# A change to a kernel

A Trainium2 kernel in raw Bass. Each change is traced through the code before it is run; then its result is given, and at the end why.

## The inputs

From the reference program:

~~~python
D_MODEL = 1024
BATCH = 1
SEQ = 256
DEPTH = 2
N_MIXERS = 2
D_FF = 2816
HG_HEADS = 8
HG_KEY = D_MODEL // HG_HEADS
HG_VAL = D_MODEL // HG_HEADS
HG_CHUNK = 64
FOX_HEADS = 16
FOX_HEAD_DIM = D_MODEL // FOX_HEADS
Q_BLOCK = 128
N_HG_LAYERS = (DEPTH + 1) // 2
N_FOX_LAYERS = DEPTH // 2
EPS = 1e-6
MASK_VALUE = -1e30
MIN_GATE = 1e-30
DEPTH_2 = 1
CHUNK = 64
SB_HEADS = 8
SB_HEAD_DIM = 64
SB_WIDTH = SB_HEADS * SB_HEAD_DIM
DA_HEADS = 4
DA_HEAD_DIM = 64
DA_V_DIM = 2 * DA_HEAD_DIM
DA_QK_WIDTH = DA_HEADS * 2 * DA_HEAD_DIM
DA_V_WIDTH = DA_HEADS * DA_V_DIM
N_SUB = 3
NEG = -1e30
IN_SIZES = (SB_WIDTH, SB_WIDTH, SB_WIDTH, DA_QK_WIDTH, DA_QK_WIDTH, DA_V_WIDTH, D_MODEL, D_MODEL)
IN_WIDTH = sum(IN_SIZES)
IN_SPLITS = tuple(int(v) for v in np.cumsum(IN_SIZES)[:-1])
_drawn_inputs = setup_inputs
def setup_inputs(seed=0):
    out = dict(first_inputs(seed))
    for name, value in second_inputs(seed + 1).items():
        if name != "x":
            out[name + "_2"] = value
    return out
def setup_inputs(seed=0):
    import zlib
    import numpy as np
    out = dict(_drawn_inputs(seed))
    spreads = {}
    factors = {'fox_q_norm_g': 7.245,
     'fox_k_norm_g': 8.0,
     'b_ada_2': 4.715,
     'da_lambda_q1_2': 40.574,
     'da_lambda_k1_2': 64.0,
     'da_lambda_q2_2': 2.96,
     'da_subln_2': 12.908}
    for name, (base, spread) in spreads.items():
        noise = np.random.default_rng([zlib.crc32(name.encode()), seed]).standard_normal(out[name].shape)
        drawn = base * np.exp(spread * noise) if base else spread * noise
        out[name] = __import__('jax').numpy.asarray(drawn.astype(out[name].dtype))
    for name, factor in factors.items():
        out[name] = (out[name] * factor).astype(out[name].dtype)
    return out
~~~

## The kernel

This version passes the check below. Parts that the changes do not touch are left out, as marked.

~~~python
import math
from contextlib import ExitStack
import numpy as np
import concourse.bass as bass
import concourse.mybir as mybir
from concourse.alu_op_type import AluOpType as ALU
F32 = mybir.dt.float32
F32R = mybir.dt.float32r
U8 = mybir.dt.uint8
ACT = mybir.ActivationFunctionType
AX_X = mybir.AxisListType.X
P = 128
T = 256
TILES = T // P
D = 1024
KD = D // P
F = 2816
FC = 256
NF = F // FC
COLS = 512
HALF = D // COLS
SLOT = 4 * COLS
SLOTS = 4
# ... lines 24 to 27 left out
DA_H, DA_D, DA_V = 4, 64, 128
# ... lines 29 to 39 left out
TM_IN = 5120
# ... lines 41 to 65 left out
    def __init__(self, kind, chunks, filled, seen, name, turned=None, norm=None):
        self.kind, self.chunks, self.filled = kind, chunks, tuple(filled)
        self.ffn, self.kept = seen["ffn"], seen["kept"]
        self.result = seen["result"]
        self.name, self.turned, self.norm = name, turned, norm
def plan():
    filled, stages = [0] * SLOTS, []
    seen = {"ffn": 0, "kept": 0, "result": 0}
    def add(kind, chunks, **more):
# ... lines 75 to 79 left out
        else:
            for s in range(SLOTS):
# ... lines 82 to 86 left out
    add("ffn", NF, name="ffn", turned=0, norm=0)
    add("in", 8, name="hg_in", turned=1, norm=1)
    add("out", 2, name="hg_out", turned=2)
    add("ffn", NF, name="ffn", turned=3, norm=2)
    add("ffn", NF, name="ffn", turned=4, norm=3)
    add("in", 8, name="fox_in", turned=5, norm=4)
    add("out", 2, name="fox_out", turned=6)
    add("ffn", NF, name="ffn", turned=7, norm=5)
    add("ffn", NF, name="ffn", turned=8, norm=6)
    add("in", 10, name="tm_in", turned=9, norm=7)
    add("branch", 4, name="branch")
    add("out", 2, name="tm_out", turned=10)
    add("ffn", NF, name="ffn", turned=11, norm=8)
    return stages
class InOrder:
    def __init__(self, engine, sem):
        self.engine, self.sem, self.n = engine, sem, 0
    def mark(self, instruction):
        self.n += 1
        instruction.then_inc(self.sem, 1)
    def wait(self):
        self.engine.wait_ge(self.sem, self.n)
    def __call__(self, instruction):
        self.mark(instruction)
        self.wait()
def positive(n):
    return not isinstance(n, int) or n > 0
def build(nc, a, out):
# ... lines 115 to 117 left out
    with ctx:
# ... lines 119 to 123 left out
        actT_hi = sb("actT_hi", [P, KD, T], F32R)
        actT_lo = sb("actT_lo", [P, KD, T], F32R)
        raw = sb("raw", [P, SLOTS, SLOT])
        w_hi = sb("w_hi", [P, SLOTS, SLOT], F32R)
        w_lo = sb("w_lo", [P, SLOTS, SLOT], F32R)
        gate = sb("gate", [P, TILES, FC])
        hidden = sb("hidden", [P, TILES, FC])
# ... lines 131 to 147 left out
        ps = ctx.enter_context(nc.psum_tensor("ps", [P, 8, COLS], F32))
# ... lines 149 to 168 left out
        d_max, d_nmax, d_sum, d_rinv = (small[:, 400 + 16 * i:416 + 16 * i].rearrange("p (h n) -> p h n", h=DA_H)
                                        for i in range(4))
        d_ss, d_std, d_rstd = (small[:, 464 + 8 * i:472 + 8 * i] for i in range(3))
        def region(at, *shape):
            n = math.prod(shape)
            r = arena[:, at:at + n]
            if len(shape) == 2:
                return r.rearrange("p (a b) -> p a b", a=shape[0])
            if len(shape) == 3:
                return r.rearrange("p (a b c) -> p a b c", a=shape[0], b=shape[1])
            return r
        xn = region(0, TILES, D)
        junk = region(2048, TILES, D)
        gate_diag = region(4096, KD, P)
        gate_row = region(16384, D)
        rows_a, rows_b = region(0, P), region(128, P)
        ada_acc = region(12288, ADA_W)
        ada_raw = region(12288 + ADA_W, 2, KD, ADA_U)
        hg_p = region(0, TILES, 4 * D)
        hg_g0, hg_g1 = region(0, 2048), region(4096, 2048)
        hg_qT, hg_kT, hg_b = region(8192, 2048), region(10240, 2048), region(12288, 2048)
        hg_sc = region(14336, TILES, HG_H, P)
        hg_sc_flat = region(14336, 2048)
        levels_raw = region(14336, len(LEVELS) * P)
        levels = hidden.rearrange("p t f -> p (t f)")[:, 0:len(LEVELS) * P // 4].bitcast(U8)
# ... lines 194 to 196 left out
        hg_cross = region(16384, HG_H, P)
        hg_o = region(4096, TILES, D)
        fx_p = region(0, TILES, 4 * D)
        fx_sq = region(8192, TILES, 2 * D)
        fx_qT, fx_kT = region(8192, KD, T), region(10240, KD, T)
        fx_s = [region(0, 1536), region(4096, 1536)]
        fx_negc = hT_lo[:, 0, :]
        fx_pick = hT_lo[:, 1, 0:FOX_H]
        tm_p = region(0, TILES, TM_IN)
        tm_qaT, tm_kaT, tm_qdT, tm_kdT = (region(10240 + 1024 * i, 4, T) for i in range(4))
        tm_bias = region(14336, DA_H, P + T)
        tm_r = [0, 1536, 5120, 6656]
        tm_yd = region(0, TILES, DA_H * DA_V)
        raw_loaded = [sem(f"raw_loaded{s}") for s in range(SLOTS)]
        hi_ready = [sem(f"hi_ready{s}") for s in range(SLOTS)]
        lo_ready = [sem(f"lo_ready{s}") for s in range(SLOTS)]
        split_used = [sem(f"split_used{s}") for s in range(SLOTS)]
# ... lines 214 to 226 left out
        turned = sem("turned")
        actT_hi_ready, actT_ready = sem("actT_hi_ready"), sem("actT_ready")
        up0_done = sem("up0_done")
        gate_ready, hidden_ready = sem("gate_ready"), sem("hidden_ready")
# ... lines 231 to 236 left out
        act_step, dve_step, pool_step = sem("act_step"), sem("dve_step"), sem("pool_step")
# ... lines 238 to 258 left out
        da_scored, da_max, da_exp, da_p, da_pT, da_pT_ready, da_y = (sem(n) for n in (
            "da_scored", "da_max", "da_exp", "da_p", "da_pT", "da_pT_ready", "da_y"))
        yd_sq, yd_mean, yd_std, yd_normed, yd_turned, yd_hi, yd_ready, tm_gates = (sem(n) for n in (
            "yd_sq", "yd_mean", "yd_std", "yd_normed", "yd_turned", "yd_hi", "yd_ready", "tm_gates"))
        tm_gd_kept = sem("tm_gd_kept")
# ... lines 264 to 277 left out
        def acc(half, t):
            return ps[:, HALF * t + half, :]
        def turned_bank(b):
            return ps[:, b, :].rearrange("p (k t) -> p k t", k=4), slice(4 * (b % 2), 4 * (b % 2) + 4), \
                slice((b // 2) * P, (b // 2 + 1) * P)
        def result_done(engine, st, t):
            if t == 0:
                engine.wait_ge(result0_done, st.result + 1)
            else:
                engine.wait_ge(split_used[3], st.filled[3] + (2 if st.kind == "ffn" else 1))
# ... lines 288 to 291 left out
        following = {id(st): nxt for st, nxt in zip(stages, stages[1:] + [None])}
# ... lines 293 to 296 left out
        def _(sp):
            def free(s, n):
                if positive(n):
                    sp.wait_ge(lo_ready[s], n)
            def up_weights(st, c):
                w_gate, w_up, _ = ffn_w[st.ffn]
                for half, (s, n) in enumerate((first_slot(st, c), (1, st.filled[1] + c))):
                    free(s, n)
                    to = raw[:, s, :].rearrange("p (k n) -> p k n", k=4)
                    ks = slice(4 * half, 4 * half + 4)
                    nc.sync.dma_start(to[:, :, 0:FC], w_gate[:, ks, bass.ds(c * FC, FC)]).then_inc(raw_loaded[s], 16)
                    nc.sync.dma_start(to[:, :, FC:COLS], w_up[:, ks, bass.ds(c * FC, FC)]).then_inc(raw_loaded[s], 16)
# ... lines 309 to 314 left out
            def proj_pair(st, i):
                for s in range(SLOTS):
# ... lines 317 to 319 left out
                    for part in range(2):
                        ks = slice(k + 2 * part, k + 2 * part + 2)
                        nc.sync.dma_start(to[:, 2 * part:2 * part + 2, :],
                                          proj_w[st.name][:, ks, bass.ds(c * COLS, COLS)]).then_inc(raw_loaded[s], 16)
# ... lines 324 to 326 left out
            for st in stages:
# ... lines 328 to 339 left out
                elif st.kind == "branch":
                    for s in range(SLOTS):
                        free(s, st.filled[s])
                        to = raw[:, s, :].rearrange("p (k n) -> p k n", k=4)
                        n = slice(COLS * (s // 2), COLS * (s // 2) + COLS)
                        for part in range(2):
                            ks = slice(2 * part, 2 * part + 2)
# ... lines 347 to 357 left out
        def _(pool):
            step = InOrder(pool, pool_step)
            nc.gpsimd.memset(eps_col, EPS).then_inc(eps_ready, 1)
            def split_lo(s, n):
                pool.wait_ge(hi_ready[s], n + 1)
                nc.gpsimd.tensor_tensor(w_lo[:, s, :], raw[:, s, :], w_hi[:, s, :].bitcast(F32), ALU.subtract)\
                    .then_inc(lo_ready[s], 1)
# ... lines 365 to 379 left out
            pool.wait_ge(turned, 4 * (by_name["hg_out"].turned + 1))
# ... lines 381 to 408 left out
                        ada_unit(piece, i, s)
                        ada_load(piece, 2 * i + 2 + s, s)
                for s in range(2):
                    ada_unit(piece, ADA_N // 2 - 1, s)
# ... lines 413 to 419 stand in the diff
            def three(to, hi, lo, whi, wlo, start, stop):
                nc.tensor.matmul(to, hi, whi, start=start, stop=False, skip_group_check=True)
                nc.tensor.matmul(to, hi, wlo, start=False, stop=False, skip_group_check=True)
                return nc.tensor.matmul(to, lo, whi, start=False, stop=stop, skip_group_check=True)
            def turn_tile(st, src, t):
                pe.wait_ge(src_ready, 2 * st.turned + t + 1)
                for k in range(KD):
                    last = nc.tensor.transpose(ps[:, 2 * t + k // 4, (k % 4) * P:(k % 4 + 1) * P],
                                               src[:, t, k * P:(k + 1) * P], ident)
                    if k % 4 == 3:
                        last.then_inc(turned, 1)
            def turn_next(st, t):
                nxt = following[id(st)]
                if nxt is not None and nxt.norm is not None:
                    turn_tile(nxt, xn, t)
            def tile_product(st, to, b, t, between=None):
                tok = slice(t * P, (t + 1) * P)
                for k in range(KD):
                    s, w = 2 * b + k // 4, slice((k % 4) * COLS, (k % 4 + 1) * COLS)
                    if k == KD - 2 and between is not None:
                        between()
                    if k % 4 == 0:
                        pe.wait_ge(actT_ready, 4 * st.turned + 2 * t + k // 4 + 1)
                        pe.wait_ge(lo_ready[s], st.filled[s] + 1)
                    last = three(to, actT_hi[:, k, tok], actT_lo[:, k, tok], w_hi[:, s, w], w_lo[:, s, w],
                                 k == 0, k == KD - 1)
                    if k % 4 == 3 and t == TILES - 1:
                        last.then_inc(split_used[s], 1)
# ... lines 448 to 455 left out
                if st.norm >= 6:
                    pe.wait_ge(gate_row_ready, st.norm - 6 + 1)
                if st.norm in (3, 4, 6):
                    ada_reduce({3: 0, 4: 1, 6: 2}[st.norm])
# ... lines 460 to 470 stand in the diff
                            tok = slice(t * P, (t + 1) * P)
                            last = three(ps[:, UP_BANK + t, :], actT_hi[:, k, tok], actT_lo[:, k, tok],
                                         w_hi[:, slot, w], w_lo[:, slot, w], k == 0, k == KD - 1)
                        if s == 1 and t == 0:
                            last.then_inc(up0_done, 1)
                    last.then_inc(split_used[slot], 1)
                def turn_hidden(c):
                    pe.wait_ge(hidden_ready, 2 * (n + c + 1))
                    for f in range(2):
                        for t in range(TILES):
                            last = nc.tensor.transpose(ps[:, HT_BANK, f * T + t * P:f * T + (t + 1) * P],
                                                       hidden[:, t, f * P:(f + 1) * P], ident)
                    last.then_inc(hT_turned, 1)
                def turn_hidden_tile(c, t):
                    pe.wait_ge(hidden_ready, 2 * (n + c) + t + 1)
                    for f in range(2):
                        last = nc.tensor.transpose(ps[:, HT_BANK + t, f * P:(f + 1) * P], hidden[:, t, f * P:(f + 1) * P],
                                                   ident)
                    last.then_inc(hT_turned, 1)
                def down(c, start):
                    pe.wait_ge(hT_ready, st.ffn * (NF - 1) + c + 1)
                    pe.wait_ge(lo_ready[2], filled[2] + c + 1)
# ... lines 493 to 495 left out
                    last.then_inc(split_used[2], 1)
                def down_half(s, f, t, start=False, stop=False, hi=hT_hi, lo=hT_lo, at=0):
                    tok = slice((t - at) * P, (t - at + 1) * P)
                    for half in range(HALF):
                        w = slice(f * D + half * COLS, f * D + (half + 1) * COLS)
                        last = three(acc(half, t), hi[:, f, tok], lo[:, f, tok], w_hi[:, s, w], w_lo[:, s, w], start, stop)
                    return last
                if n:
                    pe.wait_ge(hidden_ready, 2 * n)
# ... lines 505 to 521 left out
                pe.wait_ge(lo_ready[2], filled[2] + NF - 1)
                pe.wait_ge(lo_ready[3], filled[3] + 2)
                for t in range(TILES):
# ... lines 525 to 528 left out
                    else:
                        last.then_inc(split_used[2], 1)
# ... lines 531 to 533 left out
                    last.then_inc(split_used[3] if t else result0_done, 1)
                turn_next(st, 0)
            def proj(st):
                filled = st.filled
                def chunk(i, b):
# ... lines 539 to 541 left out
                    for s in (2 * b, 2 * b + 1):
                        pe.wait_ge(lo_ready[s], filled[s] + i + 1)
                        for t in range(TILES):
                            tok = slice(t * P, (t + 1) * P)
                            for kk in range(4):
                                k = 4 * (s % 2) + kk
                                w = slice(kk * COLS, (kk + 1) * COLS)
                                last = three(acc(b, t), actT_hi[:, k, tok], actT_lo[:, k, tok],
                                             w_hi[:, s, w], w_lo[:, s, w], k == 0, k == KD - 1)
                            if s % 2 and t == 0:
                                last.then_inc(proj0_done, 1)
                        last.then_inc(split_used[s], 1)
# ... lines 554 to 560 left out
            def gate_part(st, b, half, t, to):
                s, n = 2 * b + half, st.chunks // 2
                tok = slice(t * P, (t + 1) * P)
                pe.wait_ge(lo_ready[s], st.filled[s] + n)
                for kk in range(4):
                    k, w = 4 * half + kk, slice(kk * COLS, (kk + 1) * COLS)
                    last = three(to, actT_hi[:, k, tok], actT_lo[:, k, tok], w_hi[:, s, w], w_lo[:, s, w],
                                 k == 0, k == KD - 1)
                if t == TILES - 1:
                    last.then_inc(split_used[s], 1)
                elif half:
                    last.then_inc(gates0_done, 1)
            def gate_chunk(st, b):
                for half in range(2):
                    for t in range(TILES):
                        gate_part(st, b, half, t, acc(b, t))
# ... lines 577 to 652 left out
            def fox(st):
# ... lines 654 to 657 left out
                for t in range(TILES):
                    to = ps[:, SMALL_BANK, t * FOX_H:(t + 1) * FOX_H]
                    tok = slice(t * P, (t + 1) * P)
# ... lines 661 to 732 left out
                for half in range(2):
                    gate_part(st, 1, half, 1, acc(1, 1))
# ... lines 735 to 740 left out
            def token_mixer(st):
# ... lines 742 to 747 left out
                for n, at in enumerate(starts):
                    for k in range(4):
                        for t in range(TILES):
                            last = nc.tensor.transpose(
                                ps[:, 2 * n + k // 2, (k % 2) * T + t * P:(k % 2) * T + (t + 1) * P],
                                tm_p[:, t, at + k * P:at + (k + 1) * P], ident)
# ... lines 754 to 756 left out
                def sb_scores(j):
                    if j >= 2:
                        pe.wait_ge(sb_w, 2 * (j - 1))
                    for hh in range(2):
                        rows = slice(64 * hh, 64 * hh + 64)
# ... lines 762 to 767 left out
                def sb_suffix(j):
                    pe.wait_ge(sb_soft, j + 1)
                    soft = region(tm_r[2 * (j % 2) + 1], 2, P + T)
                    for hh in range(2):
                        z = ps[:, 2 * (j % 2) + hh, :]
                        for to, m, k in ((slice(0, T), "neg_suffix", slice(0, T)), (slice(P, T), "neg_ones", slice(T, T + P)),
                                         (slice(T, T + P), "neg_suffix", slice(T, T + P))):
# ... lines 775 to 777 left out
                def sb_weigh(j):
                    pe.wait_ge(sb_w, 2 * (j + 1))
                    w = region(tm_r[2 * (j % 2)], 2, P + T)
                    for hh in range(2):
                        h = 2 * j + hh
                        v = [tm_p[:, k, 1024 + h * SB_D:1024 + (h + 1) * SB_D] for k in range(TILES)]
# ... lines 784 to 788 left out
                parts = [(b, half, t) for b in range(2) for t in range(TILES) for half in range(2)]
                def gates(n):
                    for _ in range(n):
                        b, half, t = parts.pop(0)
                        if b and not half and not t:
                            pe.wait_ge(tm_gd_kept, 2)
                        gate_part(st, b, half, t, ps[:, 6 + t, :])
# ... lines 796 to 806 left out
                def da_scores(h):
                    if h >= 2:
                        pe.wait_ge(da_max, h - 1)
                    b = 2 * (h % 2)
                    for sub in range(2):
                        rows = slice(64 * sub, 64 * sub + 64)
                        nc.tensor.matmul(ps[:, b + sub, 0:P], tm_qdT[rows, h, 0:P], tm_kdT[rows, h, 0:P],
                                         start=True, stop=True)
                        last = nc.tensor.matmul(ps[:, b + sub, P:P + T], tm_qdT[rows, h, P:T], tm_kdT[rows, h, :],
                                                start=True, stop=True)
                    last.then_inc(da_scored, 1)
                def da_turn(h):
# ... lines 819 to 821 left out
                    if h == 0:
                        pe.wait_ge(tm_gd_kept, 4)
                    p = region(tm_r[2 * (h % 2)], 2, P + T)
# ... lines 825 to 827 left out
                def da_weigh(h):
                    pe.wait_ge(da_pT_ready, h + 1)
                    pT = region(tm_r[2 * (h % 2) + 1], 3, P)
                    v = [tm_p[:, k, 2560 + h * DA_V:2560 + (h + 1) * DA_V] for k in range(TILES)]
                    to = [ps[:, 4 + t, h * DA_V:(h + 1) * DA_V] for t in range(TILES)]
                    nc.tensor.matmul(to[0], pT[:, 0, :], v[0], start=True, stop=True)
                    nc.tensor.matmul(to[1], pT[:, 1, :], v[0], start=True, stop=False)
# ... lines 835 to 864 stand in the diff
            nc.tensor.transpose(ps[:, SMALL_BANK, P:P + 72], rows_b[0:72, :], ident[0:72, 0:72]).then_inc(cols_turned, 1)
            for st in stages:
                if st.norm == 0:
                    turn_tile(st, xn, 0)
# ... lines 869 to 881 left out
                else:
                    out_proj(st, {"hg_out": hg_o, "fox_out": fx_p[:, :, 2 * D:3 * D], "tm_out": tm_p[:, :, 3072:4096]}[st.name])
        @block.scalar
        def _(act):
            step = InOrder(act, act_step)
            def split_hi(s, n):
                act.wait_ge(raw_loaded[s], 32 * (n + 1))
                if positive(n):
                    act.wait_ge(split_used[s], n)
                nc.scalar.copy(w_hi[:, s, :], raw[:, s, :]).then_inc(hi_ready[s], 1)
            def turn(st, b):
                act.wait_ge(turned, 4 * st.turned + b + 1)
                src, ks, tok = turned_bank(b)
                if st.name == "hg_out":
                    last = nc.scalar.activation(actT_hi[:, ks, tok], src, ACT.Copy, scale=hg_g_col)
                elif st.norm is None:
                    last = nc.scalar.copy(actT_hi[:, ks, tok], src)
                else:
                    for kk in range(4):
                        k = ks.start + kk
                        if st.norm < 6:
                            last = nc.scalar.activation(actT_hi[:, k, tok], src[:, kk, :], ACT.Copy,
                                                        scale=norm_cols[:, st.norm * KD + k:st.norm * KD + k + 1])
                        else:
                            i = st.norm - 6
                            if b == kk == 0:
                                act.wait_ge(mod_ready, i + 1)
                            last = nc.scalar.activation(actT_hi[:, k, tok], src[:, kk, :], ACT.Identity,
# ... lines 910 to 920 left out
            def post(st, t):
# ... lines 922 to 925 left out
                nc.scalar.activation(junk[:, t, :].rearrange("p (h n) -> p h n", h=HALF), ps[:, HALF * t:HALF * t + HALF, :],
# ... lines 927 to 930 left out
            def load_sqrt():
                nc.scalar.activation(sqrt_col, eps_col, ACT.Sqrt).then_inc(sqrt_loaded, 1)
            def second_chunk(st):
                if st.kind == "ffn":
                    split_hi(3, st.filled[3])
# ... lines 936 to 948 left out
            def after_out(st, nxt):
                for t in range(TILES):
# ... lines 951 to 953 left out
                    for b in range(2):
                        if t == 0:
                            split_hi(b, nxt.filled[b])
# ... lines 957 to 959 left out
            def wide(st):
                if st.norm >= 6:
                    act.wait_ge(gate_wide, st.norm - 6 + 1)
                    act.wait_ge(ada_summed, ADA_N * 3)
                    nc.scalar.copy(gate_row.rearrange("p (h n) -> p h n", h=HALF), ps[:, HT_BANK:HT_BANK + 2, :])\
                        .then_inc(gate_row_ready, 1)
            def ffn(st):
                filled, n = st.filled, st.ffn * NF
                def turned_hi(c):
                    act.wait_ge(hT_turned, st.ffn * (NF + 1) + c + 1)
                    nc.scalar.copy(hT_hi[:, :, :], ps[:, HT_BANK, :].rearrange("p (f t) -> p f t", f=2)).then_inc(hT_hi_ready, 1)
                def silu(c):
                    act.wait_ge(up0_done, n + c + 1)
# ... lines 973 to 980 stand in the diff
                    turned_hi(c - 1)
                    split_hi(0, filled[0] + c)
                    silu(c)
                    split_hi(1, filled[1] + c + 1)
                split_hi(2, filled[2] + NF - 2)
                turned_hi(NF - 2)
                split_hi(3, filled[3] + 1)
                silu(NF - 1)
# ... lines 989 to 995 left out
                nxt = following[id(st)]
                if nxt is not None:
                    split_hi(0, nxt.filled[0])
                    split_hi(1, nxt.filled[1])
                load_sqrt()
                last_hi(1)
            def proj(st, keep):
                filled = st.filled
                def pair(i):
                    for b in range(2):
                        for s in ((2, 3), (0, 1))[b]:
                            split_hi(s, filled[s] + i + b)
                        act.wait_ge(proj0_done, st.kept + 2 * i + b + 1)
                        nc.scalar.copy(keep[:, 0, bass.ds((2 * i + b) * COLS, COLS)], acc(b, 0)).then_inc(kept0, 1)
# ... lines 1010 to 1014 left out
            def split_gate_weights(st):
                for s in (2, 3):
                    split_hi(s, st.filled[s] + st.chunks // 2 - 1)
            def gates(st, b, t, keep, func, bank, ready):
                if t == 0:
                    act.wait_ge(gates0_done, 2 * ("hg_in", "fox_in", "tm_in").index(st.name) + b + 1)
                else:
                    act.wait_ge(split_used[2 * b + 1], st.filled[2 * b + 1] + st.chunks // 2)
                at = (st.chunks - 2 + b) * COLS
                nc.scalar.activation(keep[:, t, at:at + COLS], bank(b, t), func).then_inc(ready, 1)
            def hgrn(st):
                for b in range(4):
                    act.wait_ge(hg_turned, b + 1)
                    nc.scalar.activation(hg_qT[:, b * COLS:(b + 1) * COLS], ps[:, b, :], ACT.Silu).then_inc(hg_q, 1)
                act.wait_ge(hg_turned, 8)
                for b in range(4):
                    at = slice(b * COLS, (b + 1) * COLS)
                    nc.scalar.activation(hg_g0[:, at], ps[:, 4 + b, :], ACT.Sigmoid).then_inc(hg_sig, 1)
                    nc.scalar.activation(hg_kT[:, at], ps[:, 4 + b, :], ACT.Sigmoid, scale=-1.0).then_inc(hg_k, 1)
# ... lines 1034 to 1039 left out
                nxt = following[id(st)]
                for n in range(len(LEVELS)):
# ... lines 1042 to 1044 left out
                    if 2 <= n < 2 + SLOTS:
                        split_hi(n - 2, nxt.filled[n - 2])
                load_sqrt()
# ... lines 1048 to 1051 left out
                for t in range(TILES):
                    act.wait_ge(hg_mean, t + 1)
                    n = slice(t * HG_H, (t + 1) * HG_H)
# ... lines 1055 to 1057 left out
            def fox(st):
# ... lines 1059 to 1071 left out
                for b, t in ((0, 0), (0, 1), (1, 0)):
                    gates(st, b, t, fx_p, ACT.Sigmoid, acc, fx_gate)
# ... lines 1074 to 1077 left out
                def weights(g):
                    s = fx_s[g % 2]
                    act.wait_ge(fx_max, g + 1)
                    for i in range(8):
                        qb, hh = i // 4, i % 4
                        at = slice(512 + hh * T, 512 + (hh + 1) * T) if qb else slice(hh * P, (hh + 1) * P)
# ... lines 1084 to 1086 left out
                gates(st, 1, 1, fx_p, ACT.Sigmoid, acc, fx_gate)
                weights(0)
                weights(1)
                nxt = following[id(st)]
                for g in range(4):
                    act.wait_ge(fx_pT, g + 1)
                    nc.scalar.copy(fx_s[g % 2][:, 0:COLS], ps[:, 3, :]).then_inc(fx_pT_act, 1)
                    split_hi(g, nxt.filled[g])
# ... lines 1095 to 1098 left out
            def token_mixer(st):
# ... lines 1100 to 1105 left out
                def softplus(j):
                    e = region(tm_r[2 * (j % 2)], 2, P + T)
# ... lines 1108 to 1113 left out
                def weights(j):
                    w = region(tm_r[2 * (j % 2)], 2, P + T)
# ... lines 1116 to 1119 left out
                def keep_gates(b):
                    for t in range(TILES):
                        gates(st, b, t, tm_p, ACT.Copy, lambda b, t: ps[:, 6 + t, :], tm_gd_kept)
                nxt = following[id(st)]
# ... lines 1124 to 1133 left out
                for b in range(2):
                    act.wait_ge(sb_y, 2 * b + 2)
                    nc.scalar.copy(actT_hi[:, 2 * b:2 * b + 2, :], ps[:, 4 + b, :].rearrange("p (k t) -> p k t", k=2))\
                        .then_inc(ya_hi, 1)
                def da_weights(h):
                    p = region(tm_r[2 * (h % 2)], 2, P + T)
                    act.wait_ge(da_max, h + 1)
                    for qb, at in ((0, slice(0, P)), (1, slice(P, P + T))):
                        for sub in range(2):
                            i = 2 * qb + sub
# ... lines 1144 to 1174 stand in the diff
                         (a["norm_pre_2"].rearrange("l i (k p) -> (l i k) p", p=P), 24),
                         (a["norm_post_2"].rearrange("l i (k p) -> (l i k) p", p=P), 24),
                         (a["c_2"].rearrange("b (k p) -> (b k) p", p=P), KD),
                         (a["hg_lb_logits"].rearrange("l (k p) -> (l k) p", p=P), HG_H), (a["hg_out_norm_g"], 1)):
# ... lines 1179 to 1193 left out
            load_sqrt()
# ... lines 1195 to 1203 left out
            for st in stages:
                nxt = following[id(st)]
# ... lines 1206 to 1214 left out
                elif st.name == "tm_in":
                    proj(st, tm_p)
                    token_mixer(st)
                elif st.kind == "branch":
                    split_hi(0, nxt.filled[0])
                    split_hi(1, nxt.filled[1])
                    for t in range(TILES):
                        turn(nxt, 2 * t)
                        turn(nxt, 2 * t + 1)
                        split_hi(2 + t, nxt.filled[2 + t])
                else:
                    load_sqrt()
                    after_out(st, nxt)
        @block.vector
        def _(dve):
            step = InOrder(dve, dve_step)
            def split_lo(s, n):
                dve.wait_ge(hi_ready[s], n + 1)
                nc.vector.tensor_tensor(w_lo[:, s, :], raw[:, s, :], w_hi[:, s, :].bitcast(F32), ALU.subtract)\
                    .then_inc(lo_ready[s], 1)
            def turn(st, b):
                dve.wait_ge(actT_hi_ready, 4 * st.turned + b + 1)
                src, ks, tok = turned_bank(b)
                lo, hi = actT_lo[:, ks, tok], actT_hi[:, ks, tok].bitcast(F32)
# ... lines 1239 to 1242 left out
                elif st.norm < 6:
                    for kk in range(4):
                        k = ks.start + kk
                        last = nc.vector.scalar_tensor_tensor(lo[:, kk, :], src[:, kk, :],
                                                              norm_cols[:, st.norm * KD + k:st.norm * KD + k + 1],
                                                              hi[:, kk, :], ALU.mult, ALU.subtract)
                else:
                    i = st.norm - 6
                    if b >= 2:
                        dve.wait_ge(actT_ready, 4 * st.turned + b - 1)
                    whole = (hidden, gate)[b % 2].rearrange("p t f -> p (t f)").rearrange("p (k t) -> p k t", k=4)
                    for kk in range(4):
                        k = ks.start + kk
                        step.mark(nc.vector.tensor_scalar(whole[:, kk, :], src[:, kk, :], mod_scale[:, i, k:k + 1],
                                                          modc[:, i, 0, k:k + 1], ALU.mult, ALU.add))
                    step.wait()
                    last = nc.vector.tensor_tensor(lo, whole, hi, ALU.subtract)
                last.then_inc(actT_ready, 1)
            def norm(st, t):
                dve.wait_ge(stds, 2 * st.norm + t + 1)
                step(nc.vector.reciprocal(n_rstd[:, t:t + 1], n_std[:, t:t + 1]))
                nc.vector.tensor_scalar(xn[:, t, :], x[:, t, :], n_rstd[:, t:t + 1], None, ALU.mult).then_inc(src_ready, 1)
            def diagonal_gate(st):
                if st.norm >= 6:
                    i = st.norm - 6
                    dve.wait_ge(mod_ready, i + 1)
                    nc.vector.tensor_tensor(gate_diag, ident.unsqueeze(1).to_broadcast([P, KD, P]),
                                            mod_gate[:, i, :].unsqueeze(2).to_broadcast([P, KD, P]), ALU.mult)\
                        .then_inc(diag_ready, 1)
            def modulation(st):
                n = st.norm
                if n in (3, 4, 6):
# ... lines 1275 to 1283 left out
            def residual(st, t):
                if st.result < 6:
                    result_done(dve, st, t)
                    for half in range(HALF):
                        at = x[:, t, half * COLS:(half + 1) * COLS]
                        last = nc.vector.scalar_tensor_tensor(at, acc(half, t), 1.0 if st.kind == "out" else 0.5, at,
                                                              ALU.mult, ALU.add)
                        if half == 0:
                            step.mark(last)
                    step.wait()
                    last.then_inc(x_ready, 1)
                else:
                    dve.wait_ge(post_std, 2 * (st.result - 6) + t + 1)
                    step(nc.vector.reciprocal(n_rstd[:, 2 + t:3 + t], n_std[:, 2 + t:3 + t]))
                    for half in range(HALF):
                        at = slice(half * COLS, (half + 1) * COLS)
                        step.mark(nc.vector.scalar_tensor_tensor(xn[:, t, at], acc(half, t), n_rstd[:, 2 + t:3 + t],
# ... lines 1301 to 1338 left out
            def ffn(st):
# ... lines 1340 to 1344 left out
                def product(c):
                    for t in range(TILES):
                        dve.wait_ge(gate_ready, 2 * (n + c) + t + 1)
                        nc.vector.tensor_tensor(hidden[:, t, :], gate[:, t, :], ps[:, UP_BANK + t, FC:COLS], ALU.mult)\
                            .then_inc(hidden_ready, 1)
# ... lines 1350 to 1363 left out
                nxt = following[id(st)]
# ... lines 1365 to 1370 left out
            def proj(st, keep):
                filled = st.filled
                def pair(i):
                    for b in range(2):
                        for s in ((2, 3), (0, 1))[b]:
                            split_lo(s, filled[s] + i + b)
                        dve.wait_ge(split_used[2 * b + 1], filled[2 * b + 1] + i + 1)
                        nc.vector.tensor_copy(keep[:, 1, bass.ds((2 * i + b) * COLS, COLS)], acc(b, 1)).then_inc(kept1, 1)
# ... lines 1379 to 1477 left out
            def fox(st):
# ... lines 1479 to 1508 left out
                def masked_max(g):
# ... lines 1510 to 1513 left out
                    s0 = s[:, 0:COLS].rearrange("p (h n) -> p h n", h=4)
                    s1 = s[:, COLS:1536].rearrange("p (h n) -> p h n", h=4)
                    step.mark(nc.vector.tensor_tensor(s0, ps[:, 0, :].rearrange("p (h n) -> p h n", h=4),
                                                      C["causal_add"].unsqueeze(1).to_broadcast([P, 4, P]), ALU.add))
                    step.mark(nc.vector.tensor_tensor(s1.rearrange("p (b h) n -> p b h n", b=2),
# ... lines 1519 to 1522 left out
                    step.mark(nc.vector.tensor_reduce(m[:, 0:4], s0, AX_X, ALU.max))
                    step.mark(nc.vector.tensor_reduce(m[:, 4:8], s1, AX_X, ALU.max))
# ... lines 1525 to 1528 left out
                for g in range(4):
                    dve.wait_ge(fx_pT, g + 1)
                    nc.vector.tensor_copy(fx_s[g % 2][:, COLS:1536].rearrange("p (b n) -> p b n", b=2), ps[:, 4:6, :])\
# ... lines 1532 to 1538 left out
                    for t in range(TILES):
# ... lines 1540 to 1544 left out
                        if t == 0:
                            step.mark(last)
                    last.then_inc(fx_o, 1)
                    split_lo(g, following[id(st)].filled[g])
# ... lines 1549 to 1556 left out
            def token_mixer(st):
# ... lines 1558 to 1567 left out
                def softplus(j):
                    e, soft = region(tm_r[2 * (j % 2)], 2, P + T), region(tm_r[2 * (j % 2) + 1], 2, P + T)
# ... lines 1570 to 1574 left out
                def mask(j):
                    dve.wait_ge(sb_sum, j + 1)
                    nc.vector.tensor_tensor(diagonal(region(tm_r[2 * (j % 2)], 2, P + T)), diagonal(scores(j)),
# ... lines 1578 to 1583 left out
                for b in range(2):
                    dve.wait_ge(ya_hi, b + 1)
                    nc.vector.tensor_tensor(actT_lo[:, 2 * b:2 * b + 2, :], ps[:, 4 + b, :].rearrange("p (k t) -> p k t", k=2),
                                            actT_hi[:, 2 * b:2 * b + 2, :].bitcast(F32), ALU.subtract).then_inc(ya_ready, 1)
                def biased_max(h):
                    b = 2 * (h % 2)
                    p = region(tm_r[2 * (h % 2)], 2, P + T)
                    dve.wait_ge(da_scored, h + 1)
                    if h >= 2:
                        dve.wait_ge(da_pT, h - 1)
                    step(nc.vector.tensor_tensor(p, ps[:, b:b + 2, 0:P + T], tm_bias[:, h, :].unsqueeze(1).to_broadcast([P, 2, P + T]),
                                                 ALU.add))
                    step.mark(nc.vector.tensor_reduce(d_max[:, h, 0:2], p[:, :, 0:P], AX_X, ALU.max))
                    step.mark(nc.vector.tensor_reduce(d_max[:, h, 2:4], p[:, :, P:P + T], AX_X, ALU.max))
                    step.wait()
                    nc.vector.tensor_scalar(d_nmax[:, h, :], d_max[:, h, :], -1.0, None, ALU.mult).then_inc(da_max, 1)
                def difference(h):
                    p = region(tm_r[2 * (h % 2)], 2, P + T)
# ... lines 1602 to 1604 left out
                    blocks = ((0, slice(0, P)), (1, slice(P, P + T)))
                    for qb, at in blocks:
                        step.mark(nc.vector.tensor_scalar(p[:, 0, at], p[:, 0, at], d_rinv[:, h, 2 * qb:2 * qb + 1], None, ALU.mult))
                    step.wait()
                    for qb, at in blocks:
                        nc.vector.scalar_tensor_tensor(p[:, 0, at], p[:, 1, at], d_rinv[:, h, 2 * qb + 1:2 * qb + 2], p[:, 0, at],
                                                       ALU.mult, ALU.add).then_inc(da_p, 1)
                dve.wait_ge(bias_loaded, 16)
# ... lines 1613 to 1622 stand in the diff
                step(nc.vector.reciprocal(d_rstd, d_std))
                for t in range(TILES):
                    nc.vector.tensor_tensor(tm_yd[:, t, :].rearrange("p (h n) -> p h n", h=DA_H),
                                            ps[:, 4 + t, :].rearrange("p (h n) -> p h n", h=DA_H),
                                            d_rstd[:, 4 * t:4 * t + 4].unsqueeze(2).to_broadcast([P, DA_H, DA_V]), ALU.mult)\
# ... lines 1628 to 1634 stand in the diff
                dve.wait_ge(tm_gates, 2)
                for half in range(HALF):
                    for s in (2 * half, 2 * half + 1):
                        dve.wait_ge(split_used[s], st.filled[s] + 1)
# ... lines 1639 to 1646 stand in the diff
                            step.mark(last)
                        else:
                            last.then_inc(src_ready, 1)
                    if half == 0:
# ... lines 1651 to 1658 left out
            step.mark(nc.vector.tensor_copy(cols[:, 0:ROWS_A], ps[:, SMALL_BANK, 0:ROWS_A]))
            step.mark(nc.vector.tensor_copy(cols[:, ROWS_A:ROWS_A + 72], ps[:, SMALL_BANK, P:P + 72]))
            step.wait()
            step.mark(nc.vector.tensor_scalar(q_g8_col, q_g_col, FOX_D ** -0.5, None, ALU.mult))
            step.mark(nc.vector.tensor_scalar(subln_s_col, subln_col, 1.0 - LAMBDA_INIT, None, ALU.mult))
# ... lines 1664 to 1681 left out
            for st in stages:
                nxt = following[id(st)]
# ... lines 1684 to 1692 left out
                elif st.name == "tm_in":
                    proj(st, tm_p)
# ... lines 1695 to 1716 left out
~~~

## The check

Each version is built for the chip and then run in the instruction-level simulator with its race detector on. The run must end, and the outputs must be finite and agree with the reference within bounds. A version can fail by a data race, a semaphore race, a deadlock, NaN or inf, wrong values, a read of memory that it has not written, or a refusal by the build. The simulator fills memory that was never written with NaN and refuses most reads of bytes that still belong to an earlier tile.

## Change 1, to the kernel above

~~~diff
--- before.py
+++ after.py
@@ -413,7 +413,7 @@
             pool.wait_ge(ada_reduced, 3)
             nc.gpsimd.dma_start(tm_bias.rearrange("p h n -> p (h n)"), a["da_bias"]).then_inc(bias_loaded, 16)
             split_gate_weights(by_name["tm_in"])
-            for s in range(SLOTS):
+            for s in (0, 2, 1, 3):
                 split_lo(s, by_name["branch"].filled[s])
         @block.tensor
         def _(pe):
@@ -460,11 +460,11 @@
             def ffn(st):
                 filled, n = st.filled, st.ffn * NF
                 def up(c, s):
-                    if s == 0 and positive(2 * (n + c)):
-                        pe.wait_ge(hidden_ready, 2 * (n + c))
                     slot, fills = (1, filled[1] + c) if s else first_slot(st, c)
                     pe.wait_ge(lo_ready[slot], fills + 1)
                     for t in range(TILES):
+                        if s == 0:
+                            pe.wait_ge(hidden_ready, 2 * (n + c) - 1 + t)
                         for kk in range(4):
                             k = 4 * s + kk
                             w = slice(kk * COLS, (kk + 1) * COLS)
@@ -835,30 +835,36 @@
                     nc.tensor.matmul(to[1], pT[:, 2, :], v[1], start=False, stop=True).then_inc(da_y, 1)
                 pe.wait_ge(sb_w, 2 * 4)
                 da_scores(0)
+                da_scores(1)
                 pe.wait_ge(ya_ready, 2)
                 for h in range(DA_H):
-                    if h + 1 < DA_H:
-                        da_scores(h + 1)
                     da_turn(h)
+                    if h + 2 < DA_H:
+                        da_scores(h + 2)
                     da_weigh(h)
+                pe.wait_ge(da_max, DA_H)
+                branch_part(following[id(st)], 0, 0)
                 for t in range(TILES):
                     pe.wait_ge(yd_normed, t + 1)
                     for h in range(DA_H):
-                        last = nc.tensor.transpose(ps[:, h // 2, (h % 2) * T + t * P:(h % 2) * T + (t + 1) * P],
+                        last = nc.tensor.transpose(ps[:, 6 + h // 2, (h % 2) * T + t * P:(h % 2) * T + (t + 1) * P],
                                                    tm_yd[:, t, h * DA_V:(h + 1) * DA_V], ident)
                 last.then_inc(yd_turned, 1)
+            def branch_part(st, n, half):
+                s = 2 * half + n
+                pe.wait_ge(lo_ready[s], st.filled[s] + 1)
+                for t in range(TILES):
+                    tok = slice(t * P, (t + 1) * P)
+                    for kk in range(4):
+                        k, w = 4 * n + kk, slice(kk * COLS, (kk + 1) * COLS)
+                        last = three(ps[:, 4 * n + 2 * half + t, :], actT_hi[:, k, tok], actT_lo[:, k, tok],
+                                     w_hi[:, s, w], w_lo[:, s, w], kk == 0, kk == 3)
+                last.then_inc(split_used[s], 1)
             def branch(st):
+                branch_part(st, 0, 1)
                 pe.wait_ge(yd_ready, 2)
-                for s in range(SLOTS):
-                    pe.wait_ge(lo_ready[s], st.filled[s] + 1)
-                    for t in range(TILES):
-                        tok = slice(t * P, (t + 1) * P)
-                        for kk in range(4):
-                            k = 4 * (s % 2) + kk
-                            w = slice(kk * COLS, (kk + 1) * COLS)
-                            last = three(ps[:, 2 * s + t, :], actT_hi[:, k, tok], actT_lo[:, k, tok],
-                                         w_hi[:, s, w], w_lo[:, s, w], kk == 0, kk == 3)
-                    last.then_inc(split_used[s], 1)
+                for half in range(HALF):
+                    branch_part(st, 1, half)
             pe.wait_ge(ident_loaded, 16)
             pe.wait_ge(rows_loaded, 16 * 12)
             nc.tensor.transpose(ps[:, SMALL_BANK, 0:ROWS_A], rows_a[0:ROWS_A, :], ident[0:ROWS_A, 0:ROWS_A])
@@ -973,8 +979,8 @@
                     nc.scalar.activation(gate[:, 0, :], ps[:, UP_BANK, 0:FC], ACT.Silu).then_inc(gate_ready, 1)
                     act.wait_ge(split_used[1], filled[1] + c + 1)
                     nc.scalar.activation(gate[:, 1, :], ps[:, UP_BANK + 1, 0:FC], ACT.Silu).then_inc(gate_ready, 1)
+                silu(0)
                 wide(st)
-                silu(0)
                 split_hi(1, filled[1] + 1)
                 with act.Fori(1, NF - 1) as c:
                     split_hi(2, filled[2] + c - 1)
@@ -1144,31 +1150,34 @@
                             nc.scalar.activation(p[:, sub, at], p[:, sub, at], ACT.Exp, bias=d_nmax[:, h, i:i + 1],
                                                  accum_out=d_sum[:, h, i:i + 1]).then_inc(da_exp, 1)
                 da_weights(0)
+                da_weights(1)
                 for h in range(DA_H):
-                    if h + 1 < DA_H:
-                        da_weights(h + 1)
                     act.wait_ge(da_pT, h + 1)
                     if h >= 2:
                         act.wait_ge(da_y, h - 1)
                     nc.scalar.copy(region(tm_r[2 * (h % 2) + 1], P + T), ps[:, 6 + h % 2, 0:P + T]).then_inc(da_pT_ready, 1)
-                    if h < 2:
-                        for s in (2 * h, 2 * h + 1):
+                    if h + 2 < DA_H:
+                        da_weights(h + 2)
+                    if h == 0:
+                        for s in (0, 2):
                             split_hi(s, nxt.filled[s])
-                    if h == DA_H - 2:
-                        act.wait_ge(tm_gd_kept, 4)
-                        for t in range(TILES):
-                            g = tm_p[:, t, 3072:TM_IN]
-                            nc.scalar.activation(g, g, ACT.Sigmoid).then_inc(tm_gates, 1)
+                load_sqrt()
                 act.wait_ge(da_y, DA_H)
                 sq = region(tm_r[2], 2, DA_H * DA_V)
                 for t in range(TILES):
                     nc.scalar.activation(sq[:, t, :], ps[:, 4 + t, :], ACT.Square).then_inc(yd_sq, 1)
                 act.wait_ge(yd_mean, 1)
                 nc.scalar.activation(d_std, d_ss, ACT.Sqrt, bias=eps_col, scale=1.0 / DA_V).then_inc(yd_std, 1)
+                for s in (1, 3):
+                    split_hi(s, nxt.filled[s])
                 act.wait_ge(yd_turned, 1)
                 for b in range(2):
-                    nc.scalar.activation(actT_hi[:, 4 + 2 * b:6 + 2 * b, :], ps[:, b, :].rearrange("p (k t) -> p k t", k=2),
+                    nc.scalar.activation(actT_hi[:, 4 + 2 * b:6 + 2 * b, :], ps[:, 6 + b, :].rearrange("p (k t) -> p k t", k=2),
                                          ACT.Copy, scale=subln_s_col).then_inc(yd_hi, 1)
+                act.wait_ge(tm_gd_kept, 4)
+                for t in range(TILES):
+                    g = tm_p[:, t, 3072:TM_IN]
+                    nc.scalar.activation(g, g, ACT.Sigmoid).then_inc(tm_gates, 1)
             nc.scalar.dma_start(ident, a["consts"][:, 0:P]).then_inc(ident_loaded, 16)
             at = 0
             for v, n in ((a["norm_g"].rearrange("l i (k p) -> (l i k) p", p=P), 48),
@@ -1613,10 +1622,11 @@
                 dve.wait_ge(sb_y, 4)
                 dve.wait_ge(lam_ready, 1)
                 biased_max(0)
+                biased_max(1)
                 for h in range(DA_H):
-                    if h + 1 < DA_H:
-                        biased_max(h + 1)
                     difference(h)
+                    if h + 2 < DA_H:
+                        biased_max(h + 2)
                 dve.wait_ge(yd_sq, 2)
                 nc.vector.tensor_reduce(d_ss, region(tm_r[2], 8, DA_V), AX_X, ALU.add).then_inc(yd_mean, 1)
                 dve.wait_ge(yd_std, 1)
@@ -1628,7 +1638,7 @@
                         .then_inc(yd_normed, 1)
                 for b in range(2):
                     dve.wait_ge(yd_hi, b + 1)
-                    nc.vector.scalar_tensor_tensor(actT_lo[:, 4 + 2 * b:6 + 2 * b, :], ps[:, b, :].rearrange("p (k t) -> p k t", k=2),
+                    nc.vector.scalar_tensor_tensor(actT_lo[:, 4 + 2 * b:6 + 2 * b, :], ps[:, 6 + b, :].rearrange("p (k t) -> p k t", k=2),
                                                    subln_s_col, actT_hi[:, 4 + 2 * b:6 + 2 * b, :].bitcast(F32), ALU.mult,
                                                    ALU.subtract).then_inc(yd_ready, 1)
             def branch(st):
@@ -1639,8 +1649,8 @@
                     for t in range(TILES):
                         at = half * COLS
                         ga, gd = (tm_p[:, t, n + at:n + at + COLS] for n in (3072, 3072 + D))
-                        step.mark(nc.vector.tensor_tensor(ga, ga, ps[:, 4 * half + t, :], ALU.mult))
-                        step.mark(nc.vector.tensor_tensor(gd, gd, ps[:, 4 * half + 2 + t, :], ALU.mult))
+                        step.mark(nc.vector.tensor_tensor(ga, ga, ps[:, 2 * half + t, :], ALU.mult))
+                        step.mark(nc.vector.tensor_tensor(gd, gd, ps[:, 4 + 2 * half + t, :], ALU.mult))
                         step.wait()
                         last = nc.vector.tensor_tensor(ga, ga, gd, ALU.add)
                         if half == 0:
~~~

### Trace

1. Hunks in order:
 - Pool splits the branch weights in slot order 0, 2, 1, 3.
 - `up` replaces one guarded `hidden_ready` wait with a wait per token tile on UP_BANK+t.
 - PE `token_mixer`: `da_scores` runs two heads ahead, and `branch_part(…, 0, 0)` starts early. The yd transposes go to banks 6, 7, and branch products go to bank `4 * n + 2 * half + t`.
 - ACT `ffn` runs `silu(0)` before `wide(st)`.
 - ACT `token_mixer` reorders `da_weights`, the `split_hi` calls and the Sigmoid, and adds a `load_sqrt`.
 - DVE rewrites the `biased_max` loop; the instruction that increments `yd_ready` reads banks 6, 7; `branch` reads the new banks.

2. Pool order. Does PE or ACT need slot 1 before slot 2? ACT issues `split_hi` for 0, 2 at h == 0 and for 1, 3 after `yd_std`, so the Pool order matches ACT. SP loads 0, 1, 2, 3; each load waits only on `lo_ready[s]` reaching the branch's fill count, which the tm_in splits supply. No later branch split gates an earlier load. In the old Pool order, slot 2 would have waited behind late slot 1. Consistent.

3. `up` values. The need: before tile t of chunk c writes UP_BANK+t, `product(c-1)` must have finished tile t. DVE increments `hidden_ready` once per tile in order, so t=0 needs 2(n+c-1)+1 = 2(n+c)-1 and t=1 needs 2(n+c). The code has `2 * (n + c) - 1 + t`, which matches. For n=0, c=1 the values are 1 and 2; at c=10, 19 and 20; for the second ffn (n=11), c=0, 21 and 22. ACT's read of bank UP_BANK+t precedes the product through `gate_ready`, so it is covered too.

4. Does `gate` or `hidden` lose protection? For c >= 1, `up0_done` for chunk c is incremented in `up(c, 1)`. If that follows `up(c, 0)`, whose t=1 trip waited 2(n+c), the gate tiles of c-1 have been consumed. ACT's `turned_hi(c - 1)` precedes `silu(c)` in the loop, so `hidden` has been transposed before `product(c)` rewrites it. While PE writes UP_BANK, DVE may read UP_BANK+1: two banks, no collision.

5. If `up` were called with n=0, c=0, the waits would be -1 and 0, where `positive` would formerly have skipped the wait. Logically a count of 0 satisfies both. Whether the builder accepts a negative immediate is not settled by any printed line, and the Trainium skill does not say. The PE call sites of `up` are left out. This stays an open risk at build.

6. DVE order before: max0, max1, diff0, max2, diff1, max3, diff2, diff3. After: the same sequence by hand. ACT before: weights0, weights1, copy0, weights2, copy1, …; after also the same, except that the weight splits now come after `da_weights(2)` and the Sigmoid has left the loop.

7. PE after: scores0, scores1, turn0, scores2, weigh0, turn1, scores3, weigh1, turn2, weigh2, turn3, weigh3. scores1 writes banks 2, 3 without `ya_ready`; those banks held stick-breaking scores, closed by `pe.wait_ge(sb_w, 2 * 4)`, while ya is in banks 4, 5 and weigh0 comes after `ya_ready`. scores2 waits `da_max` 1, and max0 needs only scores0. max2 needs `da_scored` 3 and `da_pT` 1, both from PE work already behind turn0. weights2 needs max2; copy0 precedes it on ACT and releases weigh0. turn1 needs diff1, after max2. No cycle in the first trip; h=1 repeats it with scores3, and h=2, 3 add no scores.

8. Early `branch_part(…, 0, 0)` writes banks 0, 1. Their last reader is max2; `pe.wait_ge(da_max, DA_H)` covers both it and max3 (banks 2, 3). Operands: actT k=0..3 is ready by `ya_ready` 2; slot 0 by `lo_ready[0]`. Can slot 0 arrive? ACT `split_hi(0)` at h=0 follows `da_pT` 1, and turn0 waited `tm_gd_kept` 4, so the gate products that used the slots are done. Nothing there needs yd. `branch_part` is defined after `token_mixer`, but in the same function and before the stage loop calls it.

9. yd transposes into banks 6, 7. Previous data: the p transposes, last read by ACT's h=3 copy; `da_weigh(3)` waits `da_pT_ready` 4 on PE. ACT reads 6+b after `yd_turned`, DVE reads 6+b after `yd_hi` b+1, so ACT on 7 beside DVE on 6 is legal by the bank rule in the Trainium skill's PSUM page.

10. `branch`. Part (0,1) uses slot 2, banks 2, 3: free by step 8. After `yd_ready` 2, part (1,0) uses slot 1, banks 4, 5: last read by ACT Square (`yd_sq`, awaited by DVE) and DVE's `tm_yd` (`yd_normed` 2, awaited by PE). Part (1,1) uses slot 3, banks 6, 7: their DVE reads ended at `yd_ready` 2. Each bank holds one group at a time, and each starts with kk == 0.

11. Slot meaning. SP loads columns by `s // 2`, and the old code took k from `s % 2`. New `s = 2 * half + n` keeps both. DVE reads `2 * half + t` for ga (n=0) and `4 + 2 * half + t` for gd (n=1). For half=0, banks 0, 1, 4, 5 are read after slots 0 and 1 report use, while PE may write 6, 7. Disjoint.

12. ACT moves. `split_hi` 1, 3 before `yd_turned`: that transpose needs only `yd_normed` and slot 0, so no wait loops back. Sigmoid is after `yd_hi`, still guarded by `tm_gd_kept` 4; DVE `branch` waits `tm_gates` 2. The added `load_sqrt` increments `sqrt_loaded` once more; no printed line waits on that count. Square overwrites tm_r[2] only after `da_y` 4.

13. `silu(0)` before `wide`. Could PE need `gate_row_ready` before `up0_done`? PE's wait on `gate_row_ready` has its call place left out. `silu(0)` reads UP_BANK and `wide` reads HT_BANK, so the data do not depend on each other; ring closure rests on an unseen line. Later `turned_hi(0)` comes after `wide` on ACT, so the gate copy still precedes that use.

14. Weighing: every printed bank, slot and count agrees. The riskiest new access is the early product in banks 0, 1, closed by `pe.wait_ge(da_max, DA_H)`. Residual doubts, in order met: the -1 wait at build, then the unseen `gate_row_ready` place. The forecast is a pass.

Verdict before the run: it passes the check (chance of passing: 69 in 100).

### Result

The version failed with a data race.

~~~text
RaceCondition: Single-core race (core 0)
WRITE(gate) without proper synchronization with prior op WRITE(gate) which is Activation instruction #585, but this WRITE is only synchronized with Activation instructions through #584.
Prior Instruction I-6570 : ACT Activation wait:S[up0_done]>=45 out=[dt.float32@gate_set:[[512, 128], [1, 256]]] in=[dt.float32@ps_set+2048:[[4096, 128], [1, 256]], 0, 1, 0] func=ActivationFunctionType.Silu  update:S[gate_ready]++1
Current Instruction I-7997 : DVE TensorScalarPtr wait:S[actT_ready]>=34 out=[dt.float32@gate_set:[[512, 128], [1, 128]]] in=[dt.float32@ps_set+1536:[[4096, 128], [1, 128]], dt.float32@mod_scale_set+4:[[24, 128], [1, 1]], dt.float32@modc_set+4:[[72, 128], [1, 1]]] op0=AluOpType.mult reverse0=False op1=AluOpType.add reverse1=False apply_transpose=False is_tensor_scalar_addr=False is_scalar_tensor_tensor=False is_tensor_tensor_scan=False negate_second_output=False  update:S[dve_step]++1
~~~

## Trying a fix

The earlier operation is ACT's `Silu` into `gate[:, 0, :]`, waiting for `up0_done` 45: `st.ffn` is 4 and c is 0. The current one is DVE's `tensor_scalar` in `turn`, waiting for `actT_ready` 34 = 4 * 8 + 3 - 1, so b is 3. For `st.norm >= 6` it uses `gate` as the scratch `whole`. `up0_done` needs only token tile 0, so it can come before DVE has turned tile 1. The old `wide(st)` likely held ACT until DVE had passed its turns; putting `silu(0)` first removed that, and step 13 compared only PSUM banks. ACT has to wait for all four turns, `actT_ready` at `4 * st.turned + 4`, before `silu(0)`. This keeps the new order and covers the last `ffn` too, with `norm=8`. The second `Silu`, into `gate[:, 1, :]`, is already held by `split_used[1]`.

~~~diff
--- before.py
+++ after.py
@@ -980,4 +980,6 @@
                     act.wait_ge(split_used[1], filled[1] + c + 1)
                     nc.scalar.activation(gate[:, 1, :], ps[:, UP_BANK + 1, 0:FC], ACT.Silu).then_inc(gate_ready, 1)
+                if st.norm >= 6:
+                    act.wait_ge(actT_ready, 4 * st.turned + 4)
                 silu(0)
                 wide(st)
~~~

DVE increments `actT_ready` for b = 3 after it has read the scratch, so count 36 orders both its write and its read of `gate` before the `Silu`. The wait should close no ring: the second half of `silu(0)` already needs PE's tile 1 product, which needs the same turns. The remaining risk is the unseen place of PE's `gate_row_ready` wait, since `wide` still follows `silu(0)`, and a later fault in the mixer that this race hid. A pass is likelier. Chance of passing: 75 in 100.

The patched version passed the check.

The run confirms that the `actT_ready` wait removes the race in the simulator; the patched version was not run on a chip. It cures the fault. It gives up the overlap of tile 0's `Silu` with DVE's turns of tile 1; putting `wide(st)` back first is another cure. What `wide` inherited was a guess at left-out lines. That `up0_done` needs only token tile 0 also rests on left-out calls, since the printed `up(c, 0)` takes both tiles; the message shows only that the count did not order the `Silu` against DVE's turn of tile 1. Step 13 did not compare "only PSUM banks": it also asked about a cycle.

## Why change 1 failed

The deciding rule, in the Trainium skill's overview, is that engines run independently and unsynchronized access to the same memory is a real hazard. Before the change, the wait for `gate_wide` in `wide(st)` likely protected the scratch, through `diag_ready`; the connecting calls are left out. A chip could lose the SiLU values or corrupt `actT_lo` (not run).

The trace in hindsight. Step 13 went wrong. It tested the moved `silu(0)` for a cycle and for `UP_BANK` against `HT_BANK`: "the data do not depend on each other". It left out the SBUF output and the waits that `silu(0)` had inherited from `wide`. Step 4 asked whether `gate` or `hidden` lost protection, but followed only `product`, `silu` and `turned_hi`, not every writer. Listing the writers of `gate` against the waits left before `silu(0)` would have exposed the scratch use in DVE's `turn`.

Step 5's doubt about a wait of -1 did not matter: the run got past the build, and the patched version leaves that line unchanged and passed. Step 13's doubt about the place of `gate_row_ready` did not matter either: the patched version keeps `silu(0)` ahead of `wide(st)`. Step 14 went wrong in its weighing: it named the early product in banks 0, 1 as the riskiest new access, while the moved write of `gate` was the one that failed.

To carry over. When an instruction is moved ahead of a wait on its own engine, list every other writer and reader of its output buffer and every writer of its inputs, scratch uses under another name included, and, for an operand in PSUM, every other engine's read or write of the same bank and quadrant, and check that the order that remains covers each one. A semaphore for one token tile covers scratch work on the other only where that work is ordered before its increment.
